# A change to a kernel

A Trainium2 kernel in Tile. Each change is traced through the code before it is run; then its result is given, and at the end why.

## The inputs

From the reference program:

~~~python
D_MODEL = 1024
BATCH = 1
SEQ = 1024
DEPTH = 1
DEC_BATCH = 1
DEC_SEQ = 256
PAST_LEN = 128
HEAD_DIM = 64
A_HEADS = 4
A_VDIM = 2 * HEAD_DIM
A_WIDTH = A_HEADS * A_VDIM
A_Q_COLS = A_HEADS * 2 * HEAD_DIM
A_K_COLS = A_HEADS * 2 * HEAD_DIM
A_V_COLS = A_HEADS * A_VDIM
B_HEADS = 8
B_KV_HEADS = 2
B_GROUP = B_HEADS // B_KV_HEADS
B_WIDTH = B_HEADS * HEAD_DIM
B_Q_COLS = B_HEADS * HEAD_DIM
B_K_COLS = B_KV_HEADS * HEAD_DIM
B_V_COLS = B_KV_HEADS * HEAD_DIM
MIX_WIDTH = A_WIDTH + B_WIDTH
IN_COLS = A_Q_COLS + A_K_COLS + A_V_COLS + B_Q_COLS + B_K_COLS + B_V_COLS
D_FF = 4 * D_MODEL
PLE_DIM = 256
GRID_W = 64
Q_BLOCK = 128
ROPE_THETA = 10000.0
ROPE_HALF = HEAD_DIM // 2
NORM_EPS = 1e-6
SUBLN_EPS = 1e-5
kernel_name = "hymba_diffattn_axialgqa_encoder"
_drawn_inputs = setup_inputs
def setup_inputs(seed: int = 0) -> dict:
    key = jax.random.key(seed)
    ks = jax.random.split(key, 24)
    f32 = jnp.float32
    def nrm(k, shape, scale):
        return jax.random.normal(k, shape, f32) * scale
    def gain(k, shape):
        return 1.0 + 0.02 * jax.random.normal(k, shape, f32)
    return {
        "x_prompt": nrm(ks[0], (BATCH, SEQ, D_MODEL), 1.0),
        "x_sample": nrm(ks[1], (DEC_BATCH, DEC_SEQ, D_MODEL), 1.0),
        "p_prompt": nrm(ks[2], (DEPTH, BATCH, SEQ, PLE_DIM), 1.0),
        "p_sample": nrm(ks[3], (DEPTH, DEC_BATCH, DEC_SEQ, PLE_DIM), 1.0),
        "w_in": nrm(ks[4], (DEPTH, D_MODEL, IN_COLS), D_MODEL ** -0.5),
        "g_mix": gain(ks[5], (DEPTH, D_MODEL)),
        "lambda_q1": nrm(ks[6], (DEPTH, HEAD_DIM), 0.1),
        "lambda_k1": nrm(ks[7], (DEPTH, HEAD_DIM), 0.1),
        "lambda_q2": nrm(ks[8], (DEPTH, HEAD_DIM), 0.1),
        "lambda_k2": nrm(ks[9], (DEPTH, HEAD_DIM), 0.1),
        "g_subln": gain(ks[10], (DEPTH, A_VDIM)),
        "g_qnorm": gain(ks[11], (DEPTH, HEAD_DIM)),
        "g_knorm": gain(ks[12], (DEPTH, HEAD_DIM)),
        "w_out": nrm(ks[13], (DEPTH, MIX_WIDTH, D_MODEL), MIX_WIDTH ** -0.5),
        "g_mlp": gain(ks[14], (DEPTH, D_MODEL)),
        "w_ff1": nrm(ks[15], (DEPTH, D_MODEL, D_FF), D_MODEL ** -0.5),
        "w_ff2": nrm(ks[16], (DEPTH, D_FF, D_MODEL), D_FF ** -0.5),
        "g_ple": gain(ks[17], (DEPTH, D_MODEL)),
        "w_ple_gate": nrm(ks[18], (DEPTH, D_MODEL, D_MODEL), D_MODEL ** -0.5),
        "w_ple_proj": nrm(ks[19], (DEPTH, PLE_DIM, D_MODEL), PLE_DIM ** -0.5),
        "g_final": gain(ks[20], (D_MODEL,)),
    }
def setup_inputs(seed=0):
    import zlib
    import numpy as np
    out = dict(_drawn_inputs(seed))
    spreads = {}
    factors = {'g_mix': 3.044,
     'lambda_q1': 4.076,
     'lambda_k2': 8.0,
     'g_subln': 4.835,
     'g_qnorm': 8.0,
     'g_knorm': 8.0,
     'g_mlp': 3.561,
     'g_ple': 8.0,
     'g_final': 2.942}
    for name, (base, spread) in spreads.items():
        noise = np.random.default_rng([zlib.crc32(name.encode()), seed]).standard_normal(out[name].shape)
        drawn = base * np.exp(spread * noise) if base else spread * noise
        out[name] = __import__('jax').numpy.asarray(drawn.astype(out[name].dtype))
    for name, factor in factors.items():
        out[name] = (out[name] * factor).astype(out[name].dtype)
    return out
~~~

## The kernel

This version passes the check below. Parts that the changes do not touch are left out, as marked.

~~~python
import collections
import contextlib
import functools
import itertools
from contextlib import ExitStack
import numpy as np
import concourse.bass as bass
import concourse.tile as tile
from concourse import mybir
from concourse.masks import make_identity
from concourse._compat import with_exitstack
F32 = mybir.dt.float32
F32R = mybir.dt.float32r
F16 = mybir.dt.float16
AF = mybir.ActivationFunctionType
ALU = mybir.AluOpType
AX = mybir.AxisListType
PSUM = bass.MemoryType.PSUM
DRAM = bass.MemoryType.DRAM
P = 128
D = 1024
KD = D // P
NP_TOK = 1024
NS_TOK = 256
T = NP_TOK + NS_TOK
NT = T // P
DFF = 4096
PLE = 256
SEGS = ((0, NP_TOK), (NP_TOK, NS_TOK))
TCH = ((0, 512), (512, 512), (1024, 256))
DISTW = 1920
DIST0 = 896
LAM_INIT = 0.2
SLOPES = [2.0 ** (-2.0 * (h + 1)) for h in range(4)]
def f(ap):
    return ap.bitcast(F32)
@with_exitstack
def encoder_kernel(ctx: ExitStack, tc: tile.TileContext, x, xT, pT, w_in, w_out, w_ff1, w_ff2, w_gate, w_proj,
                   g_mix, g_mlp, g_ple, g_subln, g_final, g_qn, g_kn, lams, rope, dist, y):
    nc = tc.nc
    pp2 = []
    LEAD = {4: 2000., 5: 2000., 6: 2000.}
    PRE = 14000
    Y = (2,0,2)
    NPR = 400
    QM = 0
    AW = (-7, -6, -5, -4)
    BW = (-6, -4)
    AVD = 2
    PHB = 4
    PLB = 4
    PB = 6
    QTB = 3
    WPB = 3
    OWV = ()
    TLAG = 1
    W1B = 7
    HNX = {1: 'W3', 4: 'W3', 9: 'W5'}
    TRP = 4
    FIRST = ((1, 6), (6, 6), (7, 6), (5, 8))
    NBX = (1,)
    HCP = 3
    W1S = 3
    NBB = 6
    NTB = 2
    QB = 6
    W2B = 3
    W2R = 3
    ARB = 6
    AOB = 3
    LDA = 2
    LC = 500.0
    RATIO = 0.43
    V, S, G, PE = nc.vector, nc.scalar, nc.gpsimd, nc.tensor
    dma = nc.sync.dma_start
    chain = []
    def load(*args):
        with tc.issue_after(chain[-1].ins) if chain else contextlib.nullcontext():
            chain[:] = [dma(*args)]
        return chain[0]
    def pool(name, bufs=1, side=None, space=None, stack=None):
        kw = dict(name=name, bufs=bufs, reuse_waits="tile")
        if side:
            kw["side"] = side
        if space:
            kw["space"] = space
        return (stack or ctx).enter_context(tc.tile_pool(**kw))
    cp = pool("const", side="left")
    dp = ctx.enter_context(tc.tile_pool(name="dram", bufs=1, space=DRAM))
    qd = [dp.tile([2, P, T], F32, name=f"qd{i}") for i in range(8)]
    kd = [dp.tile([2, P, T], F32, name=f"kd{i}") for i in range(5)]
    vad = [dp.tile([T, 2, P], F32, name=f"vad{i}") for i in range(4)]
    vbd = [dp.tile([T, P], F32, name=f"vbd{i}") for i in range(2)]
    md = [dp.tile([P, 4, 2, T], F32, name=f"md{i}") for i in range(2)]
    MD = {ch: md[ch // 2 % 2][:, ch % 2 + ch // 4 * 2] for ch in range(8)}
    nc.scalar.preload_act_table_set("natural_log_exp_and_others")
    ident = cp.tile([P, P], F32, name="ident")
    make_identity(nc, ident)
    mean_m = cp.tile([P, P], F32, name="mean_m")
    V.memset(mean_m, 1.0 / P)
    eps_t = cp.tile([P, 1], F32, name="eps_t")
    V.memset(eps_t, 1e-5)
    def col(name, src, n):
        t = cp.tile([P, n], F32, name=name)
        load(t, src)
        return t
    gmix = cp.tile([P, KD], F32, name="gmix")
    gmlp = cp.tile([P, KD], F32, name="gmlp")
    eps6 = cp.tile([P, 1], F32, name="eps6")
    V.memset(eps6, 1e-6)
    neglam = cp.tile([P, 1], F32, name="neglam")
    def rsqrt(dst, src, scale, eps, tp, n, tag):
        vv = tp.tile([P, n], F32, tag=f"{tag}v", name=f"{tag}v")
        uu = tp.tile([P, n], F32, tag=f"{tag}u", name=f"{tag}u")
        V.tensor_scalar(vv, src, scale, eps, op0=ALU.mult, op1=ALU.add)
        S.activation(uu, vv, AF.Ln)
        S.activation(dst, uu, AF.Exp, scale=-0.5)
        if n == 1:
            S.activation(uu, dst, AF.Copy, scale=-0.5)
            V.scalar_tensor_tensor(vv, dst, dst, vv, op0=ALU.mult, op1=ALU.mult)
            V.scalar_tensor_tensor(dst, vv, -3.0, uu, op0=ALU.add, op1=ALU.mult)
            return
        V.tensor_tensor(uu, dst, dst, op=ALU.mult)
        V.tensor_tensor(uu, uu, vv, op=ALU.mult)
        V.tensor_scalar(uu, uu, -0.5, 1.5, op0=ALU.mult, op1=ALU.add)
        V.tensor_tensor(dst, dst, uu, op=ALU.mult)
    rstd1 = cp.tile([P, NT], F32, name="rstd1")
    def split3(ps, pairs, start=True, stop=True):
        n = len(pairs)
        for i, (a, b) in enumerate(pairs):
            PE.matmul(ps, a, b, start=start and i == 0, stop=stop and i == n - 1)
    w_dma = []
    WHB = 10
    RAWB = 6
    def load_w(src, cols, n, rawp, wp, tag, lo_eng, between={}, dma=dma):
# ... lines 136 to 139 left out
        for kk in range(KD // kn):
            if kk in between:
                between[kk]()
            raw = rawp.tile([P, kn, n], F32, tag="raw", name=f"raw{tag}", bufs=RAWB if n == 256 else 2)
            w_dma[:] = [dma(raw, src[kk * kn * P:(kk + 1) * kn * P, c0:c0 + n].rearrange("(k p) c -> p k c", p=P))]
            a = wp.tile([P, kn, n], F32R, tag="wh", name=f"wh{tag}", **kw)
            b = wp.tile([P, kn, n], F32R, tag="wl", name=f"wl{tag}", **kw)
# ... lines 147 to 156 left out
    xh = xp.tile([P, KD, T], F32R, name="xh")
    xl = xp.tile([P, KD, T], F32R, name="xl")
    R = xp.tile([P, T], F32, name="R")
# ... lines 160 to 163 left out
    def pj(name):
        return ppj.tile([P, 512], F32, tag="pj", name=name)
    def weave(main, side, ratio, stop=False):
        owed = 0.0
        for c in main:
            owed += c * ratio
            while owed > 0 and side is not None:
                d = next(side, None)
                if d is None:
                    side = None
# ... lines 174 to 179 left out
        if side is not None:
            drain(side)
    def drain(gen):
        for _ in gen:
            pass
    def mm_gen(ps, pairs, step=6):
        n = len(pairs)
        for i, (a, b) in enumerate(pairs):
            PE.matmul(ps, a, b, start=i == 0, stop=i == n - 1)
            if i % step == step - 1:
                yield step * ps.free_size() * 0.422
        if n % step:
            yield (n % step) * ps.free_size() * 0.422
    def load_x(t0, n, ks=KD, k1=0, kn=4, dma=dma, tag="xr"):
        for k0 in range(k1, k1 + ks, kn):
            xr = bp.tile([P, kn, n], F32, tag=tag, name="xr", bufs=2)
            dma(xr, xT[k0 * P:(k0 + kn) * P, t0:t0 + n].rearrange("(k p) t -> p k t", p=P))
            if t0 == k0 == 0:
                load(gmix, g_mix)
            for k in range(k0, k0 + kn):
                S.activation(xh[:, k, t0:t0 + n], xr[:, k - k0], AF.Copy, scale=gmix[:, k:k + 1])
                V.scalar_tensor_tensor(xl[:, k, t0:t0 + n], xr[:, k - k0], gmix[:, k:k + 1], f(xh[:, k, t0:t0 + n]),
                                       op0=ALU.mult, op1=ALU.subtract)
    def stats_x(t0, n, dma=dma):
        for t in range(t0 // P, (t0 + n) // P):
            xt = bp.tile([P, D], F32, tag="xt", name="xt", bufs=2)
            dma(xt, x[t * P:(t + 1) * P, :])
            S.activation(xt, xt, AF.Square, accum_out=ss1[:, t:t + 1])
        t0, t1 = t0 // P, (t0 + n) // P
        rsqrt(rstd1[:, t0:t1], ss1[:, t0:t1], 1.0 / D, 1e-6, bp, t1 - t0, "r1")
    def tok_pairs(w, t):
        wh, wl = w
        c = slice(t * P, (t + 1) * P)
        pr = []
        for k in range(KD):
            pr += [(xh[:, k, c], wh[k]), (xh[:, k, c], wl[k]), (xl[:, k, c], wh[k])]
        return pr
    ss1 = bp.tile([P, NT], F32, name="ss1", bufs=1)
    cs = bp.tile([P, 2, NT, 64], F32, name="cs", bufs=1)
    rc, rs = cs[:, 0], cs[:, 1]
    gq = bp.tile([P, 64], F32, name="gq", bufs=1)
    gk = bp.tile([P, 64], F32, name="gk", bufs=1)
    def norm_rope(ps, t, nh, g):
        r1 = rstd1[:, t:t + 1]
        sq = bp.tile([P, 4, 64], F32, tag="sq", name="sq")
        zg = bp.tile([P, 4, 64], F32, tag="zg", name="zg")
        ps3 = ps[:, :nh * 64].rearrange("p (h d) -> p h d", d=64)
        S.activation(sq[:, :nh], ps3, AF.Square, scale=r1)
        V.scalar_tensor_tensor(zg[:, :nh], ps3, r1, g[:, None, :].to_broadcast([P, nh, 64]),
                               op0=ALU.mult, op1=ALU.mult)
        ss = bp.tile([P, 4], F32, tag="ss", name="ss")
        V.tensor_reduce(out=ss[:, :nh], in_=sq[:, :nh], axis=AX.X, op=ALU.add)
        rr = bp.tile([P, 4], F32, tag="rr", name="rr")
        rsqrt(rr[:, :nh], ss[:, :nh], 1.0 / 64, 1e-6, bp, nh, f"rq{nh}")
        a = bp.tile([P, 4, 64], F32, tag="ra", name="ra")
        b = bp.tile([P, 4, 64], F32, tag="rb", name="rb")
        G.tensor_tensor(a[:, :nh], zg[:, :nh], rc[:, t:t + 1, :].to_broadcast([P, nh, 64]), op=ALU.mult)
        z4 = zg[:, :nh].rearrange("p h (a b e) -> p h a b e", a=2, b=2)
        b4 = b[:, :nh].rearrange("p h (a b e) -> p h a b e", a=2, b=2)
        s4 = rs[:, t, :].rearrange("p (a b e) -> p a b e", a=2, b=2)
        for q in range(2):
            V.tensor_tensor(b4[:, :, :, q, :], z4[:, :, :, 1 - q, :],
                            s4[:, None, :, q, :].to_broadcast([P, nh, 2, 16]), op=ALU.mult)
        G.tensor_tensor(a[:, :nh], a[:, :nh], b[:, :nh], op=ALU.add)
        o = bp.tile([P, 4, 64], F32, tag="ro", name="ro", bufs=3)
        V.tensor_tensor(o[:, :nh], a[:, :nh], rr[:, :nh, None].to_broadcast([P, nh, 64]), op=ALU.mult)
        return o.rearrange("p h d -> p (h d)")
    def b_unit(u, w, hook=None):
# ... lines 248 to 251 left out
        def finish(c0, cn, trp):
            for m in range(npair):
                hl = (bp.tile([P, 2, 512], F32R, tag="qkl", name="qkl", bufs=1) if kv
                      else bp.tile([P, 2, 512], F32R, tag="xr", name="qkl", bufs=2))
                S.activation(hl[:, 0, :cn], trp[m][:, :cn], AF.Copy)
                V.tensor_tensor(hl[:, 1, :cn], trp[m][:, :cn], f(hl[:, 0, :cn]), op=ALU.subtract)
                dst = kd[4] if kv else qd[4 + 2 * u + m]
                dma(dst[:, :, c0:c0 + cn].rearrange("v p t -> p v t"), f(hl[:, :, :cn]))
        def tr(args):
            o, t, c0, cn, trp = args
            for m in range(npair):
                PE.transpose(trp[m][:, t * P - c0:t * P - c0 + P], o[:, m * P:(m + 1) * P], ident)
            if (t + 1) * P == c0 + cn:
                finish(c0, cn, trp)
        for (c0, cn) in TCH:
            trp = None
            for t in range(c0 // P, (c0 + cn) // P):
# ... lines 269 to 271 left out
                ps = pss.pop(t, None) or pp1.tile([P, 512], F32, tag=tag, name="psb", bufs=2)
                if kv and t == 0:
                    pss[1] = pp1.tile([P, 512], F32, tag="pb", name="psb", bufs=2)
# ... lines 275 to 280 left out
                if kv:
                    hl = bp.tile([P, 2, 2, 64], F32R, tag="vbl", name="vbl")
                    vps = ps[:, 128:256].rearrange("p (h d) -> p h d", d=64)
                    r1 = rstd1[:, t:t + 1]
                    S.activation(hl[:, :, 0, :], vps, AF.Copy, scale=r1)
                    V.scalar_tensor_tensor(hl[:, :, 1, :], vps, r1, f(hl[:, :, 0, :]),
                                           op0=ALU.mult, op1=ALU.subtract)
                    for j in range(2):
                        dma(vbd[j][t * P:(t + 1) * P, :], f(hl[:, j].rearrange("p v d -> p (v d)")))
                if trp is None:
                    trp = [pp1.tile([P, 512], F32, tag=f"tr{m}", name="trb", bufs=2) for m in range(npair)]
# ... lines 292 to 296 left out
    def va_unit(u, w):
        for t in range(NT):
            ps = pj("psv")
            yield from mm_gen(ps[:, :256], tok_pairs(w, t))
            hl = bp.tile([P, 2, 2, P], F32R, tag="vl", name="vl")
            v3 = ps[:, :256].rearrange("p (h d) -> p h d", d=P)
            r1 = rstd1[:, t:t + 1]
            S.activation(hl[:, :, 0, :], v3, AF.Copy, scale=r1)
            V.scalar_tensor_tensor(hl[:, :, 1, :], v3, r1, f(hl[:, :, 0, :]), op0=ALU.mult, op1=ALU.subtract)
            for j in range(2):
                dma(vad[2 * u + j][t * P:(t + 1) * P], f(hl[:, j]))
    def qk_unit(dst, scale, w):
        wh, wl = w
        for (c0, cn) in TCH:
# ... lines 311 to 315 left out
            hl = zp.tile([P, 2, 512], F32R, tag="zl", name="zl")
# ... lines 317 to 321 left out
    def qk_a(h):
        for c, dst, sc in ((512 + P * h, kd[h], 1.0), (P * h, qd[h], -0.125 / SLOPES[h])):
            w = load_w(w_in, c, P, rawp, wp, "a", G, dma=load)
            yield from qk_unit(dst, sc, w)
    def wload(c, between={}, dma=dma):
        return load_w(w_in, c, 256, bp, bp, "p", V, between, dma)
# ... lines 328 to 336 left out
    S.activation(gq, gq, AF.Copy, scale=0.125)
    def hook(t):
        if t in (0, 2, 4):
            load_x(512 + P * t, 256, dma=load)
            stats_x(512 + P * t, 256, load)
# ... lines 342 to 351 left out
    S.activation(gsub, gsub, AF.Copy, scale=1.0 - LAM_INIT)
    lam_t = bp.tile([P, D], F32, tag="xt", name="lam_t", bufs=2)[:, :256].rearrange("p (a b) -> p a b", a=4)
    load(lam_t.rearrange("p a b -> p (a b)"), lams.to_broadcast([P, 256]))
    lam_p = bp.tile([P, 2, 64], F32, name="lam_p", bufs=1)
    V.tensor_tensor(lam_p, lam_t[:, 0::2, :], lam_t[:, 1::2, :], op=ALU.mult)
    lam_e = bp.tile([P, 2], F32, name="lam_e", bufs=1)
    V.tensor_reduce(out=lam_e, in_=lam_p, axis=AX.X, op=ALU.add)
# ... lines 359 to 361 left out
    ones = bp.tile([P, P], F32, name="ones", bufs=1)
    V.memset(ones, 1.0)
    for (c0, cn) in TCH:
        ps = pj("psr")
        for t in range(c0 // P, (c0 + cn) // P):
            dg = bp.tile([P, P], F32, tag="dg", name="dg")
# ... lines 368 to 376 left out
    TILES = {
# ... lines 378 to 383 left out
    MT = 0
    def tl(tag):
        shape, dt, bufs = TILES[tag]
        return ap.tile(shape, dt, tag=tag, name=tag, bufs=bufs)
# ... lines 388 to 390 left out
    def flush():
        todo, deferred[:] = deferred[:], []
        for fn in todo:
            fn()
    def load_k(i, c):
        kt = tl("kt")
        for v in range(2):
            dma(f(kt[v * 64:(v + 1) * 64, :]), kd[i][v, c * 64:(c + 1) * 64, :])
        return kt
    def load_v(src):
        n = src.shape[1]
        vt = tl(f"vt{n}")
        dma(f(vt[:]), src.rearrange("(j p) e -> p j e", p=P))
        return vt
    def load_q(i, t0):
        qt = tl("qt")
        for dup in range(2):
            if QM:
                dma(f(qt[dup * 64:(dup + 1) * 64]), qd[i][:, :, t0:t0 + 256].rearrange("v (c d) t -> d c v t", d=64))
                continue
            for c in range(2):
                dma(f(qt[dup * 64:(dup + 1) * 64, c]),
                    qd[i][:, c * 64:(c + 1) * 64, t0:t0 + 256].rearrange("v d t -> d v t"))
        return qt
# ... lines 415 to 419 left out
    PH = {n: i for i, n in enumerate(("ld", "tr", "mx", "hi", "ex", "cb", "st", "lo", "qk", "fill", "av", "fin"))}
    def at(r, ph, fn):
        rounds[r].append((PH[ph], len(rounds[r]), fn))
    def mixed_out(r, ch, t0, get):
        st = {}
        def hi():
            st["hl"] = tl("ml")
            S.activation(st["hl"][:, 0], get(), AF.Copy)
        def lo():
            hl = st["hl"]
            G.tensor_tensor(hl[:, 1], get(), f(hl[:, 0]), op=ALU.subtract)
            dma(MD[ch][:, :, t0:t0 + 256], f(hl[:]))
            md_done[ch, t0] = True
        at(r, "fin", hi)
        at(r + 1, "fin", lo)
    def plan_unit(kind, idx, t0, c, b, shared):
# ... lines 436 to 446 left out
        def start():
            if is_a:
                if ("A", idx) not in kv:
                    kv["A", idx] = [load_k(idx, i) for i in range(2)]
                st["k"] = kv["A", idx]
            else:
                j = (idx - 4) // 2
                if ("B", j) not in kv:
                    kv["B", j] = load_k(4, j)
                st["k"] = kv["B", j]
            if c == 0:
                shared["q"] = load_q(idx, t0)
        def values():
            n = ("A", idx) if is_a else ("B", (idx - 4) // 2)
            if n not in vals:
                vals[n] = load_v(vad[idx].rearrange("t v d -> t (v d)") if is_a else vbd[n[1]])
            st["v"] = vals[n]
        at(when[0] - 3, "ld", start)
        at(when[0], "st", values)
        def qk(i, cc):
            ps = pp.tile([P, 1024], F32, tag="sc", name="sc", bufs=2)
            kt = st["k"][cc] if is_a else st["k"]
            for v in range(2):
                for h0 in range(0, sn, 512):
                    n = min(512, sn)
                    PE.matmul(ps[:, h0:h0 + n], shared["q"][:, cc, v, i * P:(i + 1) * P],
                              kt[:, s0 + h0:s0 + h0 + n], start=v == 0, stop=v == 1)
            st["ps", i, cc] = ps
            return sn * 0.844
# ... lines 476 to 488 left out
        def ex(i, cc):
            p = st["p"][i, cc]
            if is_a:
                S.activation(p[:, :sn], p[:, :sn], AF.Exp, scale=-1.0, bias=st["m", i][:, cc:cc + 1],
                             accum_out=st["l", i][:, cc:cc + 1])
            else:
                S.activation(p[:, :sn], st["ps", i, cc][:, :sn], AF.Exp, scale=1.0, bias=st["m", i][:, 0:1],
                             accum_out=st["l", i][:, 0:1])
# ... lines 497 to 515 left out
        def tr(j2):
            t = pp.tile([P, 2, 256], F32, tag="tr", name="tr", bufs=2)
            for jj in range(2):
                j = 2 * j2 + jj
                for i in range(2):
                    PE.transpose(t[:, jj, i * P:(i + 1) * P], st["ws"][i][:, j * P:(j + 1) * P], ident)
            st["tr", j2] = t
            return 436.0
        def hi(j2):
            ph = tl("ph")
            S.activation(ph, st["tr", j2], AF.Copy)
            st["ph", j2] = ph
        def lo(j2):
            pl = tl("pl")
            V.tensor_tensor(pl, st["tr", j2], f(st["ph", j2][:]), op=ALU.subtract)
            st["pl", j2] = pl
        def av(j2):
            if j2 == 0:
                st["av"] = pj("av")
            ph, pl, vt = st["ph", j2], st["pl", j2], st["v"]
            js = [(s0 // P + 2 * j2 + jj, jj) for jj in range(2)]
            pr = [(vt[:, j, 0:P], ph[:, jj]) for j, jj in js]
            if is_a:
                pr += [(vt[:, j, P:2 * P], ph[:, jj]) for j, jj in js]
            pr += [(vt[:, j, 0:P], pl[:, jj]) for j, jj in js]
            for n, (x_, y_) in enumerate(pr):
                PE.matmul(st["av"][:, :256], x_, y_, start=j2 == 0 and n == 0, stop=j2 == nj - 1 and n == len(pr) - 1)
            return 109.0 * len(pr)
# ... lines 544 to 549 left out
        if is_a:
            def f1():
                o = st["o"] = tl("o")
                sq = st["sq"] = tl("osq")
                S.activation(sq, st["av"][:, :256], AF.Square)
                S.activation(o, st["av"][:, :256], AF.Copy, scale=gsub)
            def f2():
                st["ms"] = pp.tile([P, 2, 256], F32, tag="tr", name="ms", bufs=2)[:, 0] if MT else st["av"][:, 256:]
                PE.matmul(st["ms"], mean_m, st["sq"], start=True, stop=True)
                return 430.0
            def f3():
                r, vv = tl("or"), st["sq"]
                st["or"] = r
                S.activation(r, st["ms"], AF.Ln, bias=eps_t)
                S.activation(r, r, AF.Exp, scale=-0.5)
                V.scalar_tensor_tensor(vv, st["ms"], 1e-5, r, op0=ALU.add, op1=ALU.mult)
            def f4():
                r, vv, o = st["or"], st["sq"], st["o"]
                G.tensor_tensor(vv, vv, r, op=ALU.mult)
                G.tensor_scalar(vv, vv, -0.5, 1.5, op0=ALU.mult, op1=ALU.add)
                G.tensor_tensor(r, r, vv, op=ALU.mult)
                G.tensor_tensor(o, o, r, op=ALU.mult)
# ... lines 572 to 574 left out
            at(e + 2, "fin", f4)
            mixed_out(e + 4, idx, t0, lambda: st["o"])
        else:
            def f1():
                if c == 0:
                    shared["mx"] = tl("o")
                x_, y_ = slice(c * 64, c * 64 + 64), slice(64 - c * 64, P - c * 64)
                tm = tl("osq")
                S.activation(tm[x_], st["av"][y_, :256], AF.Copy)
                V.tensor_tensor(shared["mx"][x_], st["av"][x_, :256], tm[x_], op=ALU.add)
            at(e, "fin", f1)
            if c == 1:
                mixed_out(e + 1, idx, t0, lambda: shared["mx"])
    b = 9
    for h in range(4):
# ... lines 590 to 600 left out
    def qk_dma(n):
        raws = []
        for kk in range(2):
            raw = rawp.tile([P, 4, P], F32, tag="raw", name="rawq", bufs=2)
            c0 = qk_items[n][1]
            dma(raw, w_in[kk * 512:(kk + 1) * 512, c0:c0 + P].rearrange("(k p) c -> p k c", p=P))
            raws.append(raw)
        return raws
    def qk_split(raws):
        wh, wl = [], []
        for raw in raws:
            a = wp.tile([P, 4, P], F32R, tag="wh", name="whq")
            b = wp.tile([P, 4, P], F32R, tag="wl", name="wlq")
            S.activation(a, raw, AF.Copy)
            G.tensor_tensor(b, raw, f(a[:]), op=ALU.subtract)
            wh += [a[:, i] for i in range(4)]
            wl += [b[:, i] for i in range(4)]
        return wh, wl
    qk_done = []
    def qk_rest():
        w = qk_split(qk_dma(0))
        for n, (h, col, dst, sc) in enumerate(qk_items):
# ... lines 623 to 625 left out
            for ci, (c0, cn) in enumerate(TCH):
# ... lines 627 to 631 left out
                def evac(ps=ps, c0=c0, cn=cn, dst=dst, sc=sc, eng=V if LV and not more and ci == 2 else G):
                    hl = zp.tile([P, 2, 512], F32R, tag="zl", name="zl")
                    z = f(hl[:, 1, :cn])
                    V.scalar_tensor_tensor(z, ps[:, :cn], sc, R[:, c0:c0 + cn], op0=ALU.mult, op1=ALU.mult)
                    S.activation(hl[:, 0, :cn], z, AF.Copy)
                    eng.tensor_tensor(hl[:, 1, :cn], z, f(hl[:, 0, :cn]), op=ALU.subtract)
                    dma(dst[:, :, c0:c0 + cn].rearrange("v p t -> p v t"), f(hl[:, :, :cn]))
                deferred.append(evac)
                yield 0.0
                if ci == 0 and more:
                    w = qk_split(raws)
            qk_done.append(n)
    op_state = {}
    slot_pool = {}
    def slot(tag, shape, dt, name):
        return slot_pool[tag].tile(shape, dt, tag=tag, name=name, bufs=1)
    def open_slots(pool_, tags):
        for tag in tags:
            slot_pool[tag] = pool_
            size = {"H": 2560, "L": 2560, "W": 1024, "Q": 1280, "T": 512}[tag[0]]
            slot(tag, [P, size], F32, tag)
    def open_out_proj():
        xs.close()
        fr = pool("fr", side="right")
        open_slots(fr, [f"H{i}" for i in range(7)] + [f"W{i}" for i in range(9)])
        op_state["h"] = [slot(f"H{j}", [P, 2560], F32, "h_sb") for j in range(NT // 2)]
    TORD = (0, 1, 2, 3, 8, 9, 4, 5, 6, 7)
    def h_row(t):
        j, half = divmod(TORD.index(t), 2)
        return op_state["h"][j][:, half * D:half * D + D]
    RO = 1
    LV = 0
    raw_n = itertools.count()
    ow_n = itertools.count()
    def opw_dma(ch):
        n = next(raw_n) % 2
        raws = [op_state["h"][2 * n + i + RO][:, 2 * D:] for i in range(2)]
        for i in range(2):
            dma(raws[i], w_out[ch * P:(ch + 1) * P, i * 512:i * 512 + 512])
        return raws
    def opw_split(raws):
        n = next(ow_n) % 5
        if n < 2:
            w = slot(f"H{5 + n}", [P, 2, D], F32R, "ow")
            a, b = w[:, 0], w[:, 1]
        else:
            a, b = (slot(f"W{2 * n - 4 + i}", [P, D], F32R, "ow")[:] for i in range(2))
        for i, raw in enumerate(raws):
            c = slice(i * 512, i * 512 + 512)
            S.activation(a[:, c], raw, AF.Copy)
            G.tensor_tensor(b[:, c], raw, f(a[:, c]), op=ALU.subtract)
        return a, b
    def out_proj(chs, ws, ahead, banks, first):
        raws = []
        for n, ch in enumerate(chs):
            if n >= len(ws):
                raws.append(opw_dma(ch))
                if len(raws) == 2:
                    for _ in range(Y[0]):
                        yield 0.0
                    ws.append(opw_split(raws.pop(0)))
        while raws:
            for _ in range(Y[1]):
                yield 0.0
            ws.append(opw_split(raws.pop(0)))
        nb = 0
        for it, t in enumerate(TORD):
            while any((ch, t // 2 * 256) not in md_done for ch in chs):
                yield 0.0
            mt = slot(("W6", "W7", "W8")[it % 3 if first or it < 6 else it % 2], [P, 4, 2, P], F32R, "mt")
            d = dma(f(mt[:]), md[0 if first else 1][:, :, :, t * P:(t + 1) * P])
            if first:
                with tc.issue_after(d.ins):
                    for t_ in TORD[it + 2 if it else 0:it + 3]:
                        dma(h_row(t_), x[t_ * P:(t_ + 1) * P])
# ... lines 707 to 709 left out
            for n0 in range(0, D, 512):
# ... lines 711 to 718 left out
                def evac(ps=ps, t=t, n0=n0):
                    h = h_row(t)[:, n0:n0 + 512]
                    V.tensor_tensor(h, ps, h, op=ALU.add)
                deferred.append(evac)
                yield 0.0
            if not first:
                op_done.append(t)
            if ahead and it in (2, 5):
                ahead.pop(0)()
    w_next = []
    op_done = []
    def side_work():
        yield from qk_rest()
        flush()
        open_out_proj()
        chs2 = (2, 3, 6, 7)
        ahead = []
        for ch in chs2[:2]:
            box = []
            ahead.append(lambda ch=ch: w_next.append(opw_split(opw_dma(ch))))
        yield from out_proj((0, 1, 4, 5), [], ahead, [pj], True)
        yield from out_proj(chs2, w_next, None, banks2, False)
    banks2 = [pj]
# ... lines 742 to 744 left out
    while owed > 0:
        d = next(side)
        flush()
        owed -= d
    owed = 0.0
    last = max(rounds)
    for r in range(min(rounds), last + 1):
        cost = 0.0
        todo = sorted(rounds[r], key=lambda q: q[:2])
        for ph, _, fn in todo:
            if ph < PH["fill"]:
                cost += fn() or 0.0
        flush()
        lead = sum((fn_ph == PH["av"]) * LC for fn_ph, _, _ in todo)
        owed += max((cost + lead) * (RATIO if r > 6 else 0.0), LEAD.get(r, 0.0))
        while owed > 0:
            d = next(side, None)
            if not d:
                owed = 0.0
                break
            owed -= d
        for ph, _, fn in todo:
            if ph >= PH["fill"]:
                fn()
    flush()
    ats.close()
    HT = T // 2
    HP = NT // 2
    HC = HCP * P
    HS = (slice(0, HC), slice(HC, HT))
    pp2.append(pool("pp2", space=PSUM, bufs=1))
    bank = lambda tag, name: pj(name) if tag == "pj" else pp2[0].tile([P, 512], F32, tag=tag, name=name, bufs=2)
    banks2.append(lambda name: bank("f2", name))
    fl = pool("fl", side="left")
    open_slots(fl, [f"L{i}" for i in range(1, 8)] + ["W9", "T2"])
    HSLOT = {1: 0, 6: 1, 7: 2, 5: 3, 4: 5, 2: 6, 3: 4}
    LO = {i: slot(f"L{i}", [P, 4, HT], F32R, f"nlo{i}") for i in range(1, 8)}
    HI = {}
    nts = ExitStack()
    ntp = pool("ntp", side="left", stack=nts)
    hd = [dp.tile([P, HP, D], F32, name=f"hd{i}") for i in range(2)]
    NP1 = DFF // 256
    NB = NP1 // 2
    ad = {i: [dp.tile([2, P, HT], F32, name=f"ad{i}_{b}") for b in range(NB)] for i in range(1, 8)}
    hn = {}
    w1_n = itertools.count()
    def w1_load(p, kh):
        raw = slot(("W8", "W9", "W10")[next(w1_n) % 3], [P, 4, 256], F32, "w1r")
        dma(raw, w_ff1[kh * 512:kh * 512 + 512, p * 256:(p + 1) * 256].rearrange("(k p) c -> p k c", p=P))
        w1raw.setdefault(p, []).append(raw)
    def mlp_norm(t):
        j, half = divmod(TORD.index(t), 2)
        h = h_row(t)
        dma(hd[half][:, j], h)
        pos = 2 * j + half
        hn[t] = (slot(HNX[pos], [P, D], F32, "hn") if pos in HNX else
                 ntp.tile([P, D], F32, tag="hn", name="hn", bufs=2))
        ss = ntp.tile([P, 1], F32, tag="nss", name="nss", bufs=2)
        u, v, rs = (ntp.tile([P, 1], F32, tag=f"n{n}{half}", name=f"n{n}", bufs=1) for n in "uvr")
        with tc.high_priority(offset=NPR):
            S.activation(hn[t], h, AF.Square, accum_out=ss)
            S.activation(u, ss, AF.Ln, scale=1.0 / D, bias=eps6)
            V.tensor_scalar(v, ss, 1.0 / D, 1e-6, op0=ALU.mult, op1=ALU.add)
            S.activation(rs, u, AF.Exp, scale=-0.5)
            V.scalar_tensor_tensor(v, rs, rs, v, op0=ALU.mult, op1=ALU.mult)
            V.tensor_scalar(v, v, -0.5, 1.5, op0=ALU.mult, op1=ALU.add)
            V.tensor_scalar(hn[t], h, rs, v, op0=ALU.mult, op1=ALU.mult)
    quarter = {}
    def mlp_transpose(pos):
        j, half = divmod(pos, 2)
        src = hn.pop(TORD[pos])
        for kh in range(2):
            tr = pp2[0].tile([P, 4, P], F32, tag="f1" if pos % 2 and pos < TRP else "tr", name="trn", bufs=2)
            for k in range(4):
                PE.transpose(tr[:, k], src[:, (kh * 4 + k) * P:(kh * 4 + k + 1) * P], ident)
            if j in NBX and kh == 0:
                if half == 0:
                    quarter[j] = slot("W2", [P, 2, 4, P], F32, "nb")
                b = quarter[j][:, half]
            else:
                b = ntp.tile([P, 4, P], F32, tag="nb", name="nb", bufs=NBB)
            quarter[j, kh, half] = b
            S.activation(b, tr, AF.Copy)
            yield 436.0
        if half and j < HP - 1:
            for i, b in mlp_sums(j):
                if j >= DIRECT.get(i, HP):
                    n_split(i, slice(j * P, (j + 1) * P), V, b)
                else:
                    G.dma_start(f(LO[i][:, :, j * P:(j + 1) * P]), b)
    DIRECT = {1: 1, 6: 2, 7: 3, 4: 3, 5: 3}
    def mlp_sums(j):
        b11, b21, b12, b22 = (quarter.pop((j, kh, half)) for half in range(2) for kh in range(2))
        def sum_(x, y, op, n):
            if n < 2 or j == HP - 1:
                b = ntp.tile([P, 4, P], F32, tag="nt", name="nt", bufs=NTB)
            else:
                b = op_state["h"][n + 1][:, 2 * D:].rearrange("p (k t) -> p k t", t=P)
            V.tensor_tensor(b, x, y, op=op)
            return b
        yield 1, b11
        t3 = sum_(b22, b12, ALU.subtract, 0)
        t2 = sum_(t3, b11, ALU.add, 1)
        yield 6, t2
        yield 7, t3
        yield 4, sum_(b21, t2, ALU.subtract, 2)
        yield 5, sum_(b12, b11, ALU.subtract, 3)
        yield 2, b21
        yield 3, b22
    def transposes():
        for pos in range(NT):
            yield from mlp_transpose(pos)
    O1 = (1, 6, 7, 5, 4, 2, 3)
    WSLOT = dict(zip(O1, (3, 6, 7, 0, 1, 4, 5)))
    WN = {}
    def w1_ops(p):
# ... lines 861 to 866 left out
        GS = G if p else V
        def split(i, src, eng=V):
            hl = slot(f"W{WSLOT[i]}", [P, 2, 4, P], F32R, "w1")
            h, l = ws[i] = hl[:, 0], hl[:, 1]
            S.activation(h, src, AF.Copy)
            eng.tensor_tensor(l, src, f(h), op=ALU.subtract)
        split(1, a11)
        t = slot("W2", [P, 2, 4, P], F32, "w1s")
        s3, s2 = t[:, 0], t[:, 1]
        GS.tensor_tensor(s3, a11, a21, op=ALU.subtract)
        GS.tensor_tensor(s2, a22, s3, op=ALU.subtract)
        yield
        split(6, s2)
        yield
        s4 = slot("T2", [P, 4, P], F32, "w1s")
        GS.tensor_tensor(s4, a12, s2, op=ALU.subtract)
        split(7, s3)
        yield
        s1 = slot("W2", [P, 4, P], F32, "w1s")
        GS.tensor_tensor(s1, a21, a22, op=ALU.add)
        split(5, s1)
        yield
        split(4, a22, GS)
        yield
        split(2, a12, GS)
        yield
        split(3, s4)
        if 0 < p < NP1 - 1:
            w1_load(p + 1, 1)
# ... lines 896 to 898 left out
    def n_split(i, c, lo_eng, src=None):
        if src is None:
            src = f(LO[i][:, :, c])
        if i not in HI:
            HI[i] = slot(f"H{HSLOT[i]}", [P, 4, HT], F32R, f"nhi{i}")
        S.activation(HI[i][:, :, c], src, AF.Copy)
        lo_eng.tensor_tensor(LO[i][:, :, c], src, f(HI[i][:, :, c]), op=ALU.subtract)
    trs, steps, normed, ops0 = transposes(), 0, 0, None
    w1raw = {}
    def first(i):
        n_split(i, slice(0, min(HC, DIRECT.get(i, HP) * P)), V)
    ahead = [(4 * HCP + 1, 6, lambda: next(ops0))] + [(4 * HCP + 1, n, lambda i=i: first(i)) for i, n in FIRST]
    for n, c in enumerate(side):
        flush()
        if len(op_done) >= 6 and ops0 is None:
            w1_load(0, 0)
            w1_load(0, 1)
            ops0 = w1_ops(0)
        while normed < len(op_done):
            mlp_norm(op_done[normed])
            normed += 1
        if c and n % 2 and steps < 2 * (len(op_done) - TLAG):
            next(trs)
            steps += 1
        if ahead and ahead[0][0] <= steps and ahead[0][1] <= normed:
            ahead.pop(0)[2]()
    flush()
    while normed < len(op_done):
        mlp_norm(op_done[normed])
        normed += 1
    drain(trs)
    for _, _, fn in ahead:
        fn()
    slots = itertools.cycle(("f1", "pj", "f2", "tr"))
    q_n = itertools.count()
    class Unit1:
        qs = {}
        def __init__(self, p, halves):
            self.p, self.halves = p, halves
            self.q = self.qs.setdefault(p, {})
        def put(self, i):
            tag = next(slots)
            wh, wl = WN[self.p][i]
            pss = []
            for h in self.halves:
# ... lines 944 to 947 left out
                pr += [(wh[:, k], LO[i][:, k, c]) for k in range(4)]
                pss.append(bank(tag, "f1_")[:, :c.stop - c.start])
                split3(pss[-1], pr)
            for h, ps in zip(self.halves, pss):
                self.evac(i, h, ps)
        def evac(self, i, h, ps):
            c = HS[h]
            def q(n):
                if n not in self.q:
                    t = slot(f"Q{next(q_n) % 3}", [P, 2, HT], F32, "q")
                    for x, m in enumerate((1, 6) if n in (1, 6) else (7, 5)):
                        self.q[m] = t[:, x]
                return self.q[n][:, c]
            def out(n, fi, th):
                if fi == th:
                    V.scalar_tensor_tensor(q(n), q(n), 0.0, q(n), op0=ALU.max, op1=ALU.mult)
                else:
                    S.activation(q(n), q(n), AF.Relu)
                    S.activation(q(n), q(n), AF.Square)
                if h == 1 and n != 6:
                    keep(n, self.q[n])
            def keep(n, t):
                dma(ad[{1: 1, 7: 2, 5: 4}.get(n, n)][self.p // 2][self.p % 2], t)
# ... lines 971 to 991 left out
        def sums(self):
            def keep(i, t):
                dma(ad[i][self.p // 2][self.p % 2], t)
            a11, a21, a12, a22 = (self.q[n] for n in (1, 6, 7, 5))
            s = slot("Q3", [P, 2, HT], F32, "qs")
            s3, s2 = s[:, 0], s[:, 1]
            V.tensor_tensor(s3, a11, a21, op=ALU.subtract)
            keep(7, s3)
            V.tensor_tensor(s2, a22, s3, op=ALU.subtract)
            keep(6, s2)
            V.tensor_tensor(a21, a21, a22, op=ALU.add)
            keep(5, a21)
            V.tensor_tensor(s3, a12, s2, op=ALU.subtract)
            keep(3, s3)
    units = [Unit1(0, (0,)), Unit1(0, (1,))] + [Unit1(p, (0, 1)) for p in range(1, NP1)]
    drain(ops0)
    for i in O1[4:]:
        first(i)
    for i, b in mlp_sums(HP - 1):
        n_split(i, slice(HT - P, HT), V, b)
    nts.close()
    fqs = ExitStack()
    fq = pool("fq", side="left", stack=fqs)
    open_slots(fq, ["Q0", "Q1", "Q2", "Q3", "W10"])
    w1_load(1, 0)
    w1_load(1, 1)
    w1_load(2, 0)
    n2 = [lambda i=i: n_split(i, slice(HC, HT - P), V) if DIRECT.get(i, HP) > 3 else None for i in O1]
    O2 = (1, 7, 6, 4, 5, 3, 2)
    NM = NB * len(O2)
    OPS = {}
    AR, WR, acc = {}, {}, {}
    AOS, WOS, ARS, WRS = ("H0", "H2", "H3"), ("H1", "L7", "L5"), ("L1", "L6"), ("W8", "W9", "Q0", "Q1", "Q2", "Q3")
    WSRC = {1: ((0, 0),), 7: ((1, 1), (0, 1)), 6: ((1, 0),), 4: (), 5: ((0, 1), (0, 0)), 3: ((1, 1),), 2: ((1, 0),)}
    KTS = ("W3", "W6", "W7", "W0", "W1", "W4", "W5", "W2")
# ... lines 1027 to 1029 left out
    def load2(m):
# ... lines 1031 to 1035 left out
        for x, y in WSRC[i]:
            if i == 1:
                t = kt2[b] = slot(KTS[b], [P, 2, 512], F32, "kt2")
            else:
                t = slot(WRS[next(wr_n) % 6], [P, 2, 512], F32, "w2r")
                WR[m].append(t[:])
            dma(t, w2v[b, x][:, :, y * 512:y * 512 + 512])
    def prep(m):
# ... lines 1044 to 1063 left out
    def h_of(j, half, n):
        return hq[half, n][:, j]
    def load_h(half, n, tag):
        t = hq[half, n] = slot(tag, [P, HP, 512], F32, "hq")
        dma(t, hd[half][:, :, n * 512:n * 512 + 512])
    BANKS = ("f2 pj f1 f2 tr", "pj tr f1 f2 pj", "f2 tr f1 pj tr", "f2 pj f1 f2 tr", "tr pj f1 f2 pj",
             "f1 f2 tr tr pj", "f1 f2 pj f1 f2")
    banks_of = {}
    def put2(m):
        n, b = divmod(m, NB)
        ah, al, bh, bl = OPS.pop(m)
        if b == 0:
            if O2[n] in (1, 7):
                acc[O2[n]] = slot({1: "H5", 7: "L4"}[O2[n]], [P, HP, 512], F32, "acc")
            banks_of[n] = [bank(tag, "f2_") for tag in BANKS[n].split()]
        for j in range(HP):
            c = slice(j * P, (j + 1) * P)
# ... lines 1081 to 1087 left out
        def add(e, d, x):
            e.tensor_tensor(d, d, x, op=ALU.add)
# ... lines 1090 to 1107 left out
    for n, u in enumerate(units):
        ops = w1_ops(u.p + 1) if n and u.p + 1 < NP1 else None
        for i in O1:
            if n == 0:
                n2.pop(0)()
            u.put(i)
            if ops:
                next(ops, None)
            if u.p == NP1 - 1:
                if i == 1:
# ... lines 1118 to 1126 left out
    FORD = [TORD[2 * j + h] for h in (1, 0) for j in range(HP)]
    gw, pw, n3 = [], [], {}
    g_n = itertools.count()
    def w_raw(src):
        n = next(g_n)
        t = slot("W10" if n < 4 else f"W{8 + n % 2}", [P, D], F32, "graw")
        dma(t, src)
        return t
    def gate_w(k, tags):
        raw = w_raw(w_gate[k * P:(k + 1) * P, :])
        if len(tags) == 1:
            t = slot(tags[0], [P, 2, D], F32R, "gw")
            a, b = t[:, 0], t[:, 1]
        else:
            a, b = (slot(t, [P, D], F32R, "gw")[:] for t in tags)
        S.activation(a, raw, AF.Copy, scale=gple[:, k:k + 1])
        V.scalar_tensor_tensor(b, raw, gple[:, k:k + 1], f(a), op0=ALU.mult, op1=ALU.subtract)
        gw.append((a, b))
    def proj_w(k, tag):
        raw = w_raw(w_proj[k * P:(k + 1) * P, :])
        t = slot(tag, [P, 2, D], F32R, "pw")
        S.activation(t[:, 0], raw, AF.Copy)
        V.tensor_tensor(t[:, 1], raw, f(t[:, 0]), op=ALU.subtract)
        pw.append((t[:, 0], t[:, 1]))
    gi_n = itertools.count()
    def h_half(t, n):
        j, half = divmod(TORD.index(t), 2)
        return h_of(j, half, n)
    def gate_input(t):
        n3_ = slot(("H5", "L4")[next(gi_n) % 2], [P, 2, KD, P], F32R, "n3")
        n3h, n3l = n3_[:, 0], n3_[:, 1]
        for n in range(2):
            tr = pp2[0].tile([P, 4, P], F32, tag="tr", name="trg", bufs=2)
# ... lines 1160 to 1163 left out
        ss = gq_.tile([P, 2], F32, tag="gss", name="gss")
        for n in range(2):
            jk = gq_.tile([P, 512], F32, tag="yt", name="gjk", bufs=4)
            S.activation(jk, h_half(t, n), AF.Square, accum_out=ss[:, n:n + 1])
        V.tensor_tensor(ss[:, 0:1], ss[:, 0:1], ss[:, 1:2], op=ALU.add)
        rn = gq_.tile([P, 1], F32, tag="grn", name="grn")
        rsqrt(rn, ss[:, 0:1], 1.0 / D, 1e-6, gq_, 1, "grs")
        S.activation(rn, rn, AF.Copy, scale=-1.0)
        return n3h, n3l, rn
    QUADS = {2: (0, 0, "H6"), 3: (0, 1, "L2"), 4: (1, 0, "H4"), 5: (1, 1, "L3")}
# ... lines 1174 to 1196 left out
    for ti, t in enumerate(FORD):
# ... lines 1198 to 1201 left out
        pr_ = gq_.tile([P, 2, P], F32, tag="pr", name="pr")
        dma(pr_, pT[:, t * P:(t + 1) * P].rearrange("(k p) t -> p k t", p=P))
        p_h = gq_.tile([P, 2, P], F32R, tag="p_h", name="p_h")
        p_l = gq_.tile([P, 2, P], F32R, tag="p_l", name="p_l")
# ... lines 1206 to 1208 left out
        ss = gq_.tile([P, 3], F32, tag="fss", name="fss")
        banks = [[bank("f2", "psg"), pj("psg")], [bank("f1", "psp"), bank("f1", "psp")]]
        if last:
            banks[0].append(pj("psg"))
            banks[1].append(bank("tr", "psp"))
        def gate(i):
            n0, nn = pieces[i]
# ... lines 1216 to 1221 left out
            e = gq_.tile([P, 512], F32, tag="ge", name="ge", bufs=3)[:, :nn]
            d = gq_.tile([P, 512], F32, tag="gd", name="gd")[:, :nn]
            S.activation(e, ps, AF.Exp, scale=rn)
            V.tensor_scalar(d, e, 1e18, 1.0, op0=ALU.min, op1=ALU.add)
            S.activation(e, d, AF.Ln)
            S.activation(e, e, AF.Exp, scale=-1.0)
            (V if last else G).tensor_tensor(d, d, e, op=ALU.mult)
            V.scalar_tensor_tensor(e, d, -2.0, e, op0=ALU.add, op1=ALU.mult)
            return e
        def embed(i):
            n0, nn = pieces[i]
            n = slice(n0, n0 + nn)
            pq = banks[1][i][:, :nn]
            pr = []
            for k in range(2):
                pr += [(p_h[:, k], pw[k][0][:, n]), (p_h[:, k], pw[k][1][:, n]), (p_l[:, k], pw[k][0][:, n])]
            split3(pq, pr)
            return pq
        def add(i, e, pq):
            n0, nn = pieces[i]
            n = slice(n0, n0 + nn)
            V.tensor_tensor(e, pq, e, op=ALU.mult)
            h = h_half(t, n0 // 512)[:, n0 % 512:n0 % 512 + nn]
            (V if last else G).tensor_tensor(h, h, e, op=ALU.subtract)
            S.activation(e, h, AF.Square, accum_out=ss[:, i:i + 1])
# ... lines 1247 to 1258 left out
        rf = gq_.tile([P, 1], F32, tag="rf", name="rf")
        rsqrt(rf, ss[:, 0:1], 1.0 / D, 1e-6, gq_, 1, "rf")
        for n0 in range(0, D, 512):
            n = slice(n0, n0 + 512)
            yt = gq_.tile([P, 512], F32, tag="yt", name="yt", bufs=4)
            V.scalar_tensor_tensor(yt, h_half(t, n0 // 512), rf, gfin[:, n], op0=ALU.mult, op1=ALU.mult)
            dma(y[t * P:(t + 1) * P, n], yt)
def _rope_tables():
    def angles(s):
        rows = s // 64
        r = np.repeat(np.arange(rows), 64).astype(np.float32)
        c = np.tile(np.arange(64), rows).astype(np.float32)
        fr = np.float32(10000.0) ** (-np.arange(0, 32, 2).astype(np.float32) / np.float32(32))
        fr = fr.astype(np.float32)
        return r[:, None] * fr, c[:, None] * fr
# ... lines 1274 to 1279 left out
def kernel(x_prompt, x_sample, p_prompt, p_sample, w_in, g_mix, lambda_q1, lambda_k1, lambda_q2, lambda_k2, g_subln,
# ... lines 1281 to 1302 left out
    args = [nc.dram_tensor(f"in_{n}", a.shape, mybir.dt.from_np(a.dtype), kind="ExternalInput").ap()
            for n, a in arrays.items()]
    yo = nc.dram_tensor("y", (T, D), F32, kind="ExternalOutput").ap()
# ... lines 1306 to 1311 left out
~~~

## The check

Each version is built for the chip and then run in the instruction-level simulator with its race detector on. The run must end, and the outputs must be finite and agree with the reference within bounds. A version can fail by a data race, a semaphore race, a deadlock, NaN or inf, wrong values, a read of memory that it has not written, or a refusal by the build. The simulator fills memory that was never written with NaN and refuses most reads of bytes that still belong to an earlier tile. Tile gives a tile its slot at its first write; tiles of one tag take their slots in the order in which the code first writes them, while other ready work may be reordered; a deadlock over slots is found when the kernel is built. The race detector takes semaphore waits and drains, with what follows from them, as order. Queue order serves between TensorE's matmuls and transposes, except in the row-tile case below; on another engine it does not order a compute instruction's write after an earlier compute instruction's read, whatever the distance. It also counts as data races, when nothing orders them, two engines on one PSUM bank and 32-partition quadrant, reads included; two matmuls from different row tiles of one tiling mode into one bank and quadrant; and two Pool instructions in which different Q7 cores both read or both write the same 16 partitions, the cores being counted from each operand's start partition. A wait on an engine's compute instruction covers its earlier compute instructions. Most reads of SBUF or PSUM bytes last written under another tensor's name are refused, padding included.

## Change 1, to the kernel above

~~~diff
--- before.py
+++ after.py
@@ -42,7 +42,6 @@
     LEAD = {4: 2000., 5: 2000., 6: 2000.}
     PRE = 14000
     Y = (2,0,2)
-    NPR = 400
     QM = 0
     AW = (-7, -6, -5, -4)
     BW = (-6, -4)
@@ -57,7 +56,7 @@
     W1B = 7
     HNX = {1: 'W3', 4: 'W3', 9: 'W5'}
     TRP = 4
-    FIRST = ((1, 6), (6, 6), (7, 6), (5, 8))
+    FIRST = ((1, 6), (6, 6), (7, 6))
     NBX = (1,)
     HCP = 3
     W1S = 3
@@ -792,6 +791,10 @@
         raw = slot(("W8", "W9", "W10")[next(w1_n) % 3], [P, 4, 256], F32, "w1r")
         dma(raw, w_ff1[kh * 512:kh * 512 + 512, p * 256:(p + 1) * 256].rearrange("(k p) c -> p k c", p=P))
         w1raw.setdefault(p, []).append(raw)
+    norm_ends = []
+    def behind_norm(fn):
+        with tc.issue_after(norm_ends[0].ins), tc.issue_after(norm_ends[1].ins):
+            return fn()
     def mlp_norm(t):
         j, half = divmod(TORD.index(t), 2)
         h = h_row(t)
@@ -801,14 +804,14 @@
                  ntp.tile([P, D], F32, tag="hn", name="hn", bufs=2))
         ss = ntp.tile([P, 1], F32, tag="nss", name="nss", bufs=2)
         u, v, rs = (ntp.tile([P, 1], F32, tag=f"n{n}{half}", name=f"n{n}", bufs=1) for n in "uvr")
-        with tc.high_priority(offset=NPR):
-            S.activation(hn[t], h, AF.Square, accum_out=ss)
-            S.activation(u, ss, AF.Ln, scale=1.0 / D, bias=eps6)
-            V.tensor_scalar(v, ss, 1.0 / D, 1e-6, op0=ALU.mult, op1=ALU.add)
-            S.activation(rs, u, AF.Exp, scale=-0.5)
-            V.scalar_tensor_tensor(v, rs, rs, v, op0=ALU.mult, op1=ALU.mult)
-            V.tensor_scalar(v, v, -0.5, 1.5, op0=ALU.mult, op1=ALU.add)
-            V.tensor_scalar(hn[t], h, rs, v, op0=ALU.mult, op1=ALU.mult)
+        S.activation(hn[t], h, AF.Square, accum_out=ss)
+        S.activation(u, ss, AF.Ln, scale=1.0 / D, bias=eps6)
+        V.tensor_scalar(v, ss, 1.0 / D, 1e-6, op0=ALU.mult, op1=ALU.add)
+        ends = [S.activation(rs, u, AF.Exp, scale=-0.5)]
+        V.scalar_tensor_tensor(v, rs, rs, v, op0=ALU.mult, op1=ALU.mult)
+        V.tensor_scalar(v, v, -0.5, 1.5, op0=ALU.mult, op1=ALU.add)
+        ends.append(V.tensor_scalar(hn[t], h, rs, v, op0=ALU.mult, op1=ALU.mult))
+        norm_ends[:] = ends
     quarter = {}
     def mlp_transpose(pos):
         j, half = divmod(pos, 2)
@@ -878,10 +881,10 @@
         yield
         split(6, s2)
         yield
+        split(7, s3)
+        yield
         s4 = slot("T2", [P, 4, P], F32, "w1s")
         GS.tensor_tensor(s4, a12, s2, op=ALU.subtract)
-        split(7, s3)
-        yield
         s1 = slot("W2", [P, 4, P], F32, "w1s")
         GS.tensor_tensor(s1, a21, a22, op=ALU.add)
         split(5, s1)
@@ -1004,9 +1007,11 @@
             V.tensor_tensor(s3, a12, s2, op=ALU.subtract)
             keep(3, s3)
     units = [Unit1(0, (0,)), Unit1(0, (1,))] + [Unit1(p, (0, 1)) for p in range(1, NP1)]
-    drain(ops0)
-    for i in O1[4:]:
-        first(i)
+    for _ in range(2):
+        next(ops0)
+    behind_norm(lambda: drain(ops0))
+    for i in O1[3:]:
+        behind_norm(lambda: first(i))
     for i, b in mlp_sums(HP - 1):
         n_split(i, slice(HT - P, HT), V, b)
     nts.close()
~~~

### Trace

1. Hunks in order.
 - `NPR = 400` is removed; its only use was `tc.high_priority(offset=NPR)`.
 - `FIRST` loses `(5, 8)`, so `first(5)` leaves the `ahead` list. Touches `HI[5]` (tag H3) and `LO[5]` (L5).
 - `norm_ends` and `behind_norm(fn)` are new: a helper that runs `fn` under two nested `tc.issue_after` blocks.
 - `mlp_norm` runs the same seven instructions without the priority block, and keeps the handles of the ScalarE Exp and the last VectorE `tensor_scalar`.
 - `w1_ops`: `split(7, s3)` and its yield move ahead of the `s4` subtraction (tags W7, T2, W2).
 - After `drain(trs)`: two plain `next(ops0)`, then the remaining drain and `first(i)` for `O1[3:]`, all under `behind_norm`.

2. Removal of `NPR` and the priority block. No other printed line names `NPR`. The operands of the seven instructions are unchanged: `ss`, `u`, `v`, `rs`, `hn[t]`, `h`, `eps6`. Data dependences still come from tile accesses, so only the preferred order changes. Could a lower priority starve a slot? `hn` has `bufs=2`; `mlp_norm` of a later position may stand before the transposes that free its slot, but those transposes and their `S.activation(b, tr, AF.Copy)` do not depend on the waiting Square, and other ready work may be placed first. No cycle arises here.

3. Is every half index still split? `O1 = (1, 6, 7, 5, 4, 2, 3)`. `FIRST` now covers 1, 6, 7; `O1[3:]` is 5, 4, 2, 3. Together that is all seven, each once. `first(5)` covers `slice(0, min(384, 3*128))` = 0:384. Columns 384:512 come from `mlp_sums(3)` through `j >= DIRECT.get(i, HP)` (3 >= 3), and 512:640 from `mlp_sums(HP - 1)`. `units` are put only after that, so `HI[5]` and `LO[5]` are complete before `u.put(5)`.

4. Who now makes `HI[5]`? If `first(5)` no longer runs early, the first write is in `mlp_transpose(7)`'s tail: `n_split(5, slice(384, 512), V, b)`, which calls `slot("H3", ...)`. Slot H3 belonged to `op_state["h"][3]`. Its users: `h_row` for positions 6 and 7 (residual load, evac, norm, the `hd` store), weight staging in `opw_dma`, and `op_state["h"][n + 1][:, 2 * D:]` with n = 2, the sum yielded as index 4.
 Question: does any of these come after the new tile's first write? The generator yields 4 before 5, so `n_split(4, ...)` reads `h[3]` first. The sum for 5 uses n = 3, hence `h[4]`. For j = 4, `j == HP - 1` sends the sums to tag "nt". That tail runs at the 17th `next(trs)`, which needs `2 * (len(op_done) - 1) > 16` in the loop, so ten tokens are done. No old user of H3 follows. The new order is cleaner than an early `first(5)` would be.

5. `LO[5]` for columns 0:384 is filled by `G.dma_start(f(LO[i]...), b)` for j = 0, 1, 2, all traced before `first(5)`. The split then reads LO, writes HI, and overwrites LO with the difference, the same columns on both sides. Writers precede the read.

6. Generator count in `w1_ops`. Segments after the change: (split 1, s3, s2), (split 6), (split 7), (s4, s1, split 5), (split 4), (split 2), (split 3): six yields as before on the printed lines. Lines 861 to 866 and 896 to 898 are left out. For p = 0, one `next(ops0)` is in `ahead`; all of `ahead` is run by the later loop if it was not popped. Two more reach split 6 and split 7. A StopIteration is not met, since four segments remain. The drain takes them.

7. Buffers in that reorder. `s3, s2 = t[:, 0], t[:, 1]` live in W2. `s1 = slot("W2", ...)` takes the same slot with `bufs=1`. Question: is `s2` still alive when s4 reads it? `GS.tensor_tensor(s4, a12, s2, ...)` precedes the first write of `s1` in the code, so s4 is an accessor of `t` and `s1` waits for the release of `t`. T2's previous tile is last read by `split(3, s4)` of the preceding p, which precedes the new write.
 For p = 1 the steps run after `put(1)`, `put(6)`, `put(7)`, `put(5)`, and so on. Split 7 writes W7 after `put(7)` has read the old W7; split 5 writes W0 after `put(5)`. p = 8 and p = 15 are the same. Each slot is rewritten after its consumer is issued in the code, and the tile release carries the wait.

8. W6 and W7 for p = 0: the second out-projection's `mt` tiles use W6 and W7 from `it >= 6`. All its matmuls are traced before the two `next(ops0)`. The releases precede the new first writes. W5 holds `hn` of position 9 (`HNX`); split 3 writes W5 inside the final drain, after `drain(trs)` traced the transposes that read it.

9. `behind_norm`. `norm_ends[:] = ends` after ten norms holds position 9's Exp (ScalarE) and final `tensor_scalar` (VectorE). Both indices exist. The edge reaches only instructions on the named instruction's engine, so nothing odd is demanded of a DMA or GpSimd. The `.ins` attribute is used on DMA handles elsewhere; an engine call returning the same kind of handle is likely, not printed.

10. Can the new edges make a cycle? They run from later-traced instructions to norm 9. Norm 9 needs: the evac of its row, W5 free of the `ow` tile (n = 4, read by out-projection matmuls traced earlier), `nss` and `nu1`, `nv1`, `nr1` freed by position 7's norm. None needs split 2 to 5 or `first(5, 4, 2, 3)`. Slots those blocks free are not awaited by norm 9. No cycle.

11. Do NoSync edges replace needed waits? The Trainium skill's page on the vector engine (DVE Perf Modes) warns that a same-engine read after a write needs a semaphore. In the blocks, VectorE writes W and LO halves and ScalarE writes H and W halves; none reads `v`, `rs` or `hn`. The reuse of W5 and of H4 (`first(3)`) goes through tile release: W5's first writer waits on the PE transposes, which follow the VectorE write; H4's first writer is on ScalarE, while the edge partner reading `h` is on VectorE. So no pair has its real dependence merged with the added edge.

12. Operands and space: no shape, dtype, pool or PSUM bank changes; p = 0 still puts `GS` on VectorE. GpSimd sees only SBUF for p > 0, in unchanged order s3, s2, s4, s1.

13. Weighing. The riskiest access is the first write of `HI[5]` over `op_state["h"][3]`; it closes by `yield 4` preceding `yield 5` in `mlp_sums`, with `j == HP - 1` avoiding H3 afterwards. The `s4` read of `s2` closes by standing before `slot("W2", ...)`. Remaining doubt is how nested `issue_after` blocks behave. The forecast is a pass.

Verdict before the run: it passes the check (chance of passing: 90 in 100).

### Result

The version passed the check.

## Why change 1 passed

A near version deadlocked:

~~~text
DeadlockException: Deadlock detected!
Tile w1r_10322 (needed by I-10323, InstDMACopy from kernel.py::792) is waiting for a slot of tag 'W9' of pool 'fl' (bufs=1); all of that tag's slots are held by w1r_9918.
Tile w1r_10320 (needed by I-10321, InstDMACopy from kernel.py::792) is waiting for a slot of tag 'W8' of pool 'fr' (bufs=1); all of that tag's slots are held by w1r_9916.
Tile mt_10143 (needed by I-10144, InstDMACopy from kernel.py::701) is waiting for a slot of tag 'W7' of pool 'fr' (bufs=1); all of that tag's slots are held by w1_10118.
[cut]
~~~

From that version to this one:

~~~diff
--- before.py
+++ after.py
@@ -911,5 +911,5 @@
     def first(i):
         n_split(i, slice(0, min(HC, DIRECT.get(i, HP) * P)), V)
-    ahead = [(4 * HCP + 1, 6, lambda: next(ops0))] + [(4 * HCP + 1, 6, lambda: next(ops0))] * 2 + [(4 * HCP + 1, n, lambda i=i: first(i)) for i, n in FIRST]
+    ahead = [(4 * HCP + 1, 6, lambda: next(ops0))] + [(4 * HCP + 1, n, lambda i=i: first(i)) for i, n in FIRST]
     for n, c in enumerate(side):
         flush()
@@ -1008,4 +1008,6 @@
             keep(3, s3)
     units = [Unit1(0, (0,)), Unit1(0, (1,))] + [Unit1(p, (0, 1)) for p in range(1, NP1)]
+    for _ in range(2):
+        next(ops0)
     behind_norm(lambda: drain(ops0))
     for i in O1[3:]:
~~~

The place most easily broken is tag W7. In the second `out_proj`, `("W6", "W7", "W8")[it % 3 if first or it < 6 else it % 2]` gives W6 at `it` 8 and W7 at `it` 9. After this change the second and third segments of `w1_ops(0)` are `split(6, s2)` and `split(7, s3)`, which take W6 and W7.

What keeps it right is that `for _ in range(2): next(ops0)` stands after the loop over `side`, so every `mt` tile comes first in code order.

The near version queued both steps in `ahead` with threshold `4 * HCP + 1`, 13. The 13th transpose step needs `2 * (len(op_done) - TLAG)` above 12, so eight tokens done; the last `mt` is still to come. The message agrees: `mt_10143` waits for W7, held by `w1_10118`, which is split 7's tile, since `WSLOT` gives W7 to index 7 alone. That tile's readers in `put(7)` include columns 384:640 of `LO[7]`, which need the last tokens, and those need `mt`: a cycle.

The W8 and W9 waits look like followers: loads for p = 1 and 2 behind the p = 0 raws. The message is cut.

The deciding rule, that one tag's tiles are first written in code order, is the checker's stated rule, and the message agrees.

On a chip. No chip run of this version is shown, and a pass in the simulator leaves that open.

The trace in hindsight. Step 8 decided it: "All its matmuls are traced before the two `next(ops0)`" is the fact that the near version lacks.

The counts hold on recount: seven segments and, on the printed lines, six yields in `w1_ops`, four segments left after three calls, the 17th `next(trs)` needing ten tokens, and `O1[3:]` being 5, 4, 2, 3.

Steps 9 and 13 left a guess open, that an engine call returns a handle with `.ins` and that nested `issue_after` blocks work. The pass shows that both build here. Step 6 rested partly on left-out lines of `w1_ops` and said so. Step 8 did not work out how early the steps could have moved; `it` 8 and 9 set that limit.

To carry over. When steps of a generator that write single-buffer tags are moved between an interleaved loop and the code after it, list the later first writes of the same tags in the interleaved work, and check that the moved tile's readers do not depend on them.
